# A change to a kernel

A Trainium2 kernel in raw Bass. Each change is traced through the code before it is run; then its result is given, and at the end why.

## The inputs

From the reference program:

~~~python
D_MODEL = 2048
BATCH = 1
SEQ = 256
DEPTH = 1
MIX_WIDTH = D_MODEL
ATTN_WIDTH = MIX_WIDTH // 2
REC_WIDTH = MIX_WIDTH - ATTN_WIDTH
N_ATTN_HEADS = 8
V_HEAD_DIM = ATTN_WIDTH // N_ATTN_HEADS
QK_NOPE_DIM = 128
QK_ROPE_DIM = 64
QK_HEAD_DIM = QK_NOPE_DIM + QK_ROPE_DIM
Q_LORA_RANK = 512
KV_LORA_RANK = 256
ROPE_THETA = 10000.0
Q_BLOCK = 128
N_REC_HEADS = 8
REC_HEAD_DIM = REC_WIDTH // N_REC_HEADS
CONV_WIDTH = 4
LRU_C = 8.0
N_PEER_HEADS = 8
PEER_TOPK = 16
N_KEYS = 128
N_EXPERTS = N_KEYS * N_KEYS
PEER_QUERY_DIM = 256
PEER_HALF = PEER_QUERY_DIM // 2
TOKEN_CHUNK = 128
EPS = 1e-6
OFF_CQ = 0
OFF_CKV = OFF_CQ + Q_LORA_RANK
OFF_KR = OFF_CKV + KV_LORA_RANK
OFF_XR = OFF_KR + QK_ROPE_DIM
OFF_YG = OFF_XR + REC_WIDTH
IN_COLS = OFF_YG + REC_WIDTH
DEPTH_2 = 2
GRID_W = 64
CTX_LEN = 256
D_MLSTM = D_MODEL // 2
N_MLSTM_HEADS = 4
MLSTM_HEAD_DIM = D_MLSTM // N_MLSTM_HEADS
MLSTM_CHUNK = 64
QK_CONV = 3
N_DIR = 2
D_POOL = D_MODEL - D_MLSTM
D_SGU = D_MODEL
def setup_inputs(seed=0):
    out = dict(first_inputs(seed))
    for name, value in second_inputs(seed + 1).items():
        if name != "x":
            out[name + "_2"] = value
    return out
def setup_inputs(seed=0):
    import zlib
    import numpy as np
    out = dict(_drawn_inputs(seed))
    spreads = {}
    factors = {'b_rgate': 4.877,
     'b_igate': 2.826,
     'ffn_norm_g': 7.313,
     'ctx_2': 8.0,
     'c_ctx_2': 6.251,
     'ada_b_2': 5.298,
     'conv_qk_2': 54.424,
     'b_igate_2': 64.0,
     'b_fgate_2': 3.56,
     'mh_norm_g_2': 8.0,
     'pool_scale_2': 8.0,
     'sgu_ln_g_2': 8.0,
     'sgu_ln_b_2': 45.24,
     'b_sp_2': 7.182}
    for name, (base, spread) in spreads.items():
        noise = np.random.default_rng([zlib.crc32(name.encode()), seed]).standard_normal(out[name].shape)
        drawn = base * np.exp(spread * noise) if base else spread * noise
        out[name] = __import__('jax').numpy.asarray(drawn.astype(out[name].dtype))
    for name, factor in factors.items():
        out[name] = (out[name] * factor).astype(out[name].dtype)
    return out
~~~

## The kernel

This version passes the check below. Parts that the changes do not touch are left out, as marked.

~~~python
from contextlib import ExitStack
import numpy as np
import concourse.bass as bass
from concourse import mybir
F32 = mybir.dt.float32
F32R = mybir.dt.float32r
I32 = mybir.dt.int32
U32 = mybir.dt.uint32
ALU = mybir.AluOpType
ACT = mybir.ActivationFunctionType
AX = mybir.AxisListType
P = 128
D = 2048
S = 256
TT = S // P
KD = D // P
EPS, LN_EPS = 1e-6, 1e-5
NH, DN, DR = 8, 128, 64
DQ = DN + DR
ATT = REC = 1024
QL, KVL = 512, 256
RG_C = 8.0
PH, PK, NKEY = 8, 16, 128
MH, MD = 4, 256
GRID_W = 64
POOL_WINDOWS = (2, 4, 8, 16)
PG = 256
SH = 8
ALPHA = 4.0 ** 0.25
NEG = -1.0e30
RING = 4
PIECES = 4
BANKS = 8
ROWS = 10
N_ADA = 3 * D // 512
ROW_LIST = [("u", 0, j) for j in range(P)]
ROW_LIST += [("u", 1, _j) for _j in range(P)]
ROW_LIST += [("v", _tt, _j) for _tt in range(TT) for _j in range(P)]
ROW_AT = {row: n for n, row in enumerate(ROW_LIST)}
FIRST_ROWS, FIRST_PLACES = 18, 6
def row_slot(n):
    return n % FIRST_PLACES if n < FIRST_ROWS else (n - FIRST_ROWS + FIRST_PLACES) % ROWS
ADA_ORDER = tuple(range(24))
ADA_START = (0,)
ADA_ATT = {2 * n - 1: n for n in range(1, 9)}
ADA_OUT = (9, 10)
ADA_PEER = (11, 12, 13, 14)
ADA_POST = (22, 23)
LAT = (("l_q", 0), ("l_q", 1), ("l_k", 0), ("l_k", 1), ("l_g", 0), ("l_v", 0), ("l_v", 1), ("l_u", 0), ("l_u", 1),
       ("l_o", 0), ("l_o", 1), ("l_zp", 0), ("l_zp", 1), ("l_z", 0), ("l_z", 1))
LAT_ADA = {("l_q", 0): 15, ("l_k", 0): 16, ("l_v", 0): 17, ("l_u", 0): 18, ("l_o", 0): 19, ("l_zp", 0): 20,
           ("l_z", 0): 21}
LAT_HEAD = {("l_u", 1): 0, ("l_o", 0): 1, ("l_o", 1): 2, ("l_zp", 0): 3}
LO_POOL = ("l_u", "l_o", "l_zp", "l_z")
COLS = {}
_at = 0
for _name, _n in (("mix_g", 16), ("q_g", 4), ("kv_g", 2), ("attn_g", 8), ("rec_g", 8), ("conv_w", 32),
                  ("conv_b", 8), ("b_rg", 8), ("b_ig", 8), ("lam", 8), ("conv_qk", 48), ("ada_b", 96),
                  ("b_sp", 8), ("cond", 32), ("b_i", 1), ("b_f", 1)):
    COLS[_name] = (_at, _n)
    _at += _n
NCOLS = _at
CONSTS = {}
_at = 0
for _name, _n in (("ident", 128), ("upto", 128), ("zeros", 128), ("from", 128), ("ones", 128), ("iota", 16),
                  ("freq", 32), ("sum4", 2)):
    CONSTS[_name] = (_at, _n)
    _at += _n
NCONSTS = _at
class Plan:
    def __init__(self):
        self.unit, self.slot, self.release, self.loads = {}, {}, [], []
        self.used = self.piece_used = 0
        self.lo = {"dve": 0, "pool": 0}
        self.piece, self.piece_release, self.piece_lo = {}, [], []
    def units(self, name, n):
        for i in range(n):
            self.unit[name, i] = len(self.unit)
    def gemm(self, name, chunks, slots, units, width):
        for c in range(chunks):
            for i in range(units):
                self.unit[name, c * units + i] = len(self.unit)
            for s in range(slots):
                self.slot[name, c, s] = len(self.loads)
                self.loads.append((name, c, s, width))
                if s < slots - 1:
                    self.used += 1
                    self.release.append(("used", self.used))
                else:
                    self.release.append(("unit", self.unit[name, (c + 1) * units - 1]))
# ... lines 91 to 107 left out
    def split_gemm(self, name, chunks, units):
        for c in range(chunks):
            self.split_chunk(name, c, units)
    def turn(self, c):
        self.unit["adaT", c] = len(self.unit)
    def ada(self, chunks):
        for n, c in enumerate(chunks):
            self.gemm(("ada", c), 1, 4, 1, 2048)
            if n:
                self.unit["adaT", chunks[n - 1]] = len(self.unit)
        if chunks:
            self.unit["adaT", chunks[-1]] = len(self.unit)
    def mlstm(self, h):
        for name in ("mb", "ms"):
            for i in (2 * h, 2 * h + 1):
                self.unit[name, i] = len(self.unit)
def make_plan():
    p = Plan()
    p.ada(ADA_START)
    p.units("xT", 8)
    p.gemm("in_q", 1, 4, 2, 2048)
# ... lines 129 to 136 left out
    p.units("qkT", 16)
    for step in range(2 * NH + 2):
        for name, lag in (("score", 0), ("probT", 1), ("pv", 2)):
            if 0 <= step - lag < 2 * NH:
                p.unit[name, step - lag] = len(p.unit)
        if step in ADA_ATT:
            p.ada((ADA_ATT[step],))
    p.units("rec_ss", 1)
    p.units("attT", 4)
    p.gemm("w_out", 4, 4, 2, 2048)
    p.ada(ADA_OUT)
    p.units("fT", 8)
    for c in range(4):
        p.gemm(("pq", c), 1, 4, 4, 2048)
        p.units(("psc", c), TT)
    p.ada(ADA_PEER)
    p.gemm("c_k", 2, 4, 4, 2048)
    p.gemm("c_g", 1, 1, 1, 256)
    p.gemm("c_v", 2, 4, 2, 2048)
    p.units("x2T", 8)
    for step in LAT:
        name, c = step
        if step in LAT_ADA:
            p.gemm(("ada", LAT_ADA[step]), 1, 4, 1, 2048)
        if name == "l_g":
            p.gemm("l_g", 1, 1, 1, 256)
        else:
            p.split_chunk(name, c, 4 if name in ("l_q", "l_k") else 2)
        if step in LAT_ADA:
            p.turn(LAT_ADA[step])
        if step == ("l_u", 0):
            p.units("gT", 1)
            p.mlstm(0)
        if step in LAT_HEAD:
            h = LAT_HEAD[step]
            for i in range(4):
                p.unit["mn", 4 * h + i] = len(p.unit)
            if h + 1 < MH:
                p.mlstm(h + 1)
        if step == ("l_zp", 1):
            p.units("rT", 4)
            p.units("yp", 4)
        if step == ("l_z", 0):
            for i in range(4):
                p.unit["yT", i] = len(p.unit)
# ... lines 182 to 184 left out
    p.split_gemm("w_even", 4, 2)
    p.ada(ADA_POST)
    p.units("x3T", 8)
    p.split_gemm("odd", 12, 2)
# ... lines 189 to 193 left out
def build(nc, t, out):
    plan = make_plan()
    ctx = ExitStack()
    with ctx:
        def sb(name, n, dt=F32):
            return ctx.enter_context(nc.sbuf_tensor(name, [P, n], dt))
        sems = {}
        def sem(name):
            if name not in sems:
                sems[name] = ctx.enter_context(nc.semaphore(name))
            return sems[name]
# ... lines 205 to 207 left out
        X = sb("X", TT * D)
        HT = sb("HT", KD * S)
        XN = sb("XN", TT * D)
        W = sb("W", 22336)
        base = ring_base + 4 * (RING + PIECES) * 2048
        assert nc.sbuf_base == base + 4 * (3 * 4096 + 22336)
        def over(name, words):
            return nc.alloc_sbuf_tensor_at(name, [P, KD * S], F32R, offset=base + 4 * words)\
                .ap().rearrange("p (k s) -> p k s", k=KD)
        HI = over("hi", 4096)
        LO_EVEN = over("lo_even", 12288)
        HI_Y = over("hi_y", 12288 + 16392)
        LO_Y = over("lo_y", 12288 + 10248)
        LO_ODD = over("lo_odd", 8192)
        GATE_W = nc.alloc_sbuf_tensor_at("gate_w", [P, 512], F32R, offset=base + 4 * (12288 + 10248)).ap()
        col = sb("col", NCOLS)
        cst = sb("cst", NCONSTS)
        ada = sb("ada", 2 * 48 * 2)
        stat = sb("stat", 288)
        pos = sb("pos", TT, I32)
        psum = ctx.enter_context(nc.psum_tensor("psum", [P, BANKS * 512], F32))
        def w(at, n):
            return W[:, at:at + n]
        heads_g = w(21144, 2 * DQ)
        trig = w(21568, 2 * TT * 32)
        def column(name, i=0):
            at = COLS[name][0] + i
            return col[:, at:at + 1]
        def column8(name):
            return col[:, COLS[name][0]:COLS[name][0] + 8]
        def const(name, lo=0, hi=None):
            at, n = CONSTS[name]
            return cst[:, at + lo:at + (n if hi is None else hi)]
        def st(at, n=1):
            return stat[:, at:at + n]
        IDENT = const("ident")
        ONES = const("ones")
        CAUSAL = cst[:, CONSTS["zeros"][0]:CONSTS["zeros"][0] + 256]
        FWD_MASK = cst[:, CONSTS["upto"][0]:CONSTS["upto"][0] + 256]
        BWD_MASK = CAUSAL
# ... lines 248 to 252 left out
        XR = w(0, 2072).rearrange("p (j s) -> p j s", j=8)
        GA = w(0, 2048)
        XC = w(2072, 2048)
        xc3 = XC.rearrange("p (j s) -> p j s", j=8)
        RR = w(4120, 2048)
        II = w(6168, 2048)
        YG = w(8216, 2048)
        WG = w(10264, 2048).rearrange("p (g h n) -> p g h n", g=2, h=8)
        TMP = w(10264, 2048)
        CQ = w(12312, 1024).rearrange("p (t n) -> p t n", t=TT)
        CKR = w(13336, 640).rearrange("p (t n) -> p t n", t=TT)
        CQT = w(13976, 1024).rearrange("p (k s) -> p k s", k=4)
        CKVT = w(15000, 512).rearrange("p (k s) -> p k s", k=2)
        QR = w(15512, 3072).rearrange("p (t n) -> p t n", t=TT)
        qr4 = w(15512, 3072).rearrange("p (t h n) -> p t h n", t=TT, h=NH)
        KV = X[:, :].rearrange("p (t n) -> p t n", t=TT)
        kv4 = X[:, :].rearrange("p (t h n) -> p t h n", t=TT, h=NH)
        kr4 = w(18584, 1024).rearrange("p (t h n) -> p t h n", t=TT, h=NH)
        SQ = w(19608, 1536)
        AO = w(12312, 2048).rearrange("p (t n) -> p t n", t=TT)
        SC = w(19608, 512).rearrange("p (b n) -> p b n", b=2)
        PR = w(20120, 512).rearrange("p (b n) -> p b n", b=2)
        PT = w(20632, 512).rearrange("p (b n) -> p b n", b=2)
        MIX = w(15512, 4096).rearrange("p (k s) -> p k s", k=KD)
        QT = HT[:, 0:2048].rearrange("p (h s) -> p h s", h=NH)
        KT = HT[:, 2048:4096].rearrange("p (h s) -> p h s", h=NH)
        QRT = XN[0:DR, 0:2048].rearrange("p (h s) -> p h s", h=NH)
        KRT = XN[0:DR, 2048:4096].rearrange("p (h s) -> p h s", h=NH)
        PQ = w(0, 4096).rearrange("p (k s) -> p k s", k=KD)
        KEYS = w(4096, 2048).rearrange("p (k n) -> p k n", k=KD)
        SS = w(6144, 4096).rearrange("p (t k n) -> p t k n", t=TT, k=16)
        GF = w(10240, 2048)
# ... lines 285 to 287 left out
        TOP = w(10432, 32).rearrange("p (h n) -> p h n", h=2)
        POS = w(10464, 32).bitcast(U32).rearrange("p (h n) -> p h n", h=2)
        HALF_I = w(10496, 64).bitcast(U32)
        HALF_F = w(10560, 64)
        PICK = w(10624, 64)
        CAND = w(10752, 512)
        cand4 = CAND.rearrange("p (h a b) -> p h a b", h=2, a=PK)
        cand3 = CAND.rearrange("p (h c) -> p h c", h=2)
        HOT = w(11264, 1024)
        EARLY_ROWS = nc.alloc_sbuf_tensor_at("early_rows", [P, PIECES * 2048], F32,
                                             offset=ring_base + 4 * RING * 2048).ap()
        ROW = [w(14336, 2048), w(12288, 2048)]
# ... lines 300 to 308 left out
        def row_place(n):
            slot = row_slot(n)
            return ROW[slot], sem(f"row_full{slot}"), 16 * slot_turn[n]
        def row_taken(eng, n):
            eng.wait_ge(sem("row_used"), n + 1)
        EIDX = w(21568, 256).bitcast(I32)
        PGATE = w(21824, 256)
        PACT = w(22080, 256)
        KC2 = w(16392, 2048).rearrange("p (j s) -> p j s", j=8)
        VC = w(18440, 2056).rearrange("p (t h n) -> p t h n", t=TT, h=MH)
        LIF = w(20496, 1024).rearrange("p (g s) -> p g s", g=2)
        QL2 = w(4096, 2048).rearrange("p (j s) -> p j s", j=8)
        KL2 = w(6144, 2048).rearrange("p (j s) -> p j s", j=8)
        VL = w(8192, 2056).rearrange("p (t h n) -> p t h n", t=TT, h=MH)
        DEC = [w(10248, 1024).rearrange("p (k s) -> p k s", k=4),
               w(11272, 1024).rearrange("p (k s) -> p k s", k=4)]
        GROWS = w(12296, 2048).rearrange("p (g s) -> p g s", g=4)
        ZP = w(12296, 2048).rearrange("p (t n) -> p t n", t=TT)
        OG = w(14344, 2048).rearrange("p (t n) -> p t n", t=TT)
        ZT = [w(14344 + 1024 * c, 1024).rearrange("p (t n) -> p t n", t=TT) for c in range(2)]
        UP = XN[:, 0:2048].rearrange("p (t n) -> p t n", t=TT)
        HM = XN[:, 2048:4096].rearrange("p (t n) -> p t n", t=TT)
        POOLW = w(4096, 2048).rearrange("p (k n) -> p k n", k=8)
        RT = w(6144, 2048).rearrange("p (k s) -> p k s", k=8)
        PSC = w(8192, 1024)
        MHG = w(9216, 1024)
        WHOLE_Y = w(4096, 2048).rearrange("p (b n) -> p b n", b=4)
        GBC = w(0, 2048)
        LNB = w(2048, 2048)
        LNG = w(6144, 2048)
        WHOLE = w(8192, 2048).rearrange("p (b n) -> p b n", b=4)
# ... lines 340 to 342 left out
        SLG = w(12288, 2048)
        SLB = w(14336, 2048)
        WSP = w(16384, 1024).rearrange("p (h n) -> p h n", h=SH)
        GBC1 = w(4096, 2048)
        LNG1 = w(17408, 2048)
        LNB1 = w(19456, 2048)
        ada_v = ada[:, :].rearrange("p (l k c) -> p l k c", l=2, k=48)
        POOLC = w(21568, 512)
        cond_s = sb("cond_s", 64)
        ADAROW = sb("adarow", 512)[:, :]
        def bank(key):
            b = plan.unit[key] % BANKS
            return psum[:, 512 * b:512 * b + 512]
        def wait_unit(eng, key):
            u = plan.unit[key]
            eng.wait_ge(sem(f"bank_full{u % BANKS}"), u // BANKS + 1)
        def give(ins, key):
            u = plan.unit[key]
            ins.then_inc(sem(f"bank_free{u % BANKS}"), 1)
        def gave(eng, key):
            u = plan.unit[key]
            eng.wait_ge(sem(f"bank_free{u % BANKS}"), u // BANKS + 1)
        def chain(eng, name):
            count = [0]
            def seq(ins):
                count[0] += 1
                ins.then_inc(sem(name), 1)
                eng.wait_ge(sem(name), count[0])
            return seq
# ... lines 372 to 396 left out
        def _(pool):
            nc.gpsimd.memset(cond_s[:, 32:64], 0.0).then_inc(sem("cond_zero"), 1)
            nc.gpsimd.memset(XR[:, :, 0:3], 0.0).then_inc(sem("padded"), 1)
            for n, (table, tt, j) in enumerate(ROW_LIST):
                if table == "u" and j % 32 == 0:
                    pool.wait_ge(sem(f"idx_ready{tt}"), j // 32 + 1)
                if slot_before[n] is not None:
                    row_taken(pool, slot_before[n])
                elif row_slot(n) == 6:
# ... lines 406 to 416 left out
            def whole_lo(name, hi, lo, whole, units):
                for i in units:
                    n = i // 2
                    pool.wait_ge(sem(name + "_act"), n + 1)
                    nc.gpsimd.tensor_tensor(lo[:, 2 * i:2 * i + 2, :],
                                            whole[:, n % 2, :].rearrange("p (a s) -> p a s", a=2),
                                            hi[:, 2 * i:2 * i + 2, :], ALU.subtract).then_inc(sem(name + "_pool"), 1)
            whole_lo("x2T", HI, LO_EVEN, WHOLE, range(0, 8, 2))
            for name, c in LAT:
                if name in LO_POOL:
                    for j in range(8):
# ... lines 428 to 438 left out
        def _(pe):
            def open_unit(key):
                u = plan.unit[key]
                if u >= BANKS:
                    pe.wait_ge(sem(f"bank_free{u % BANKS}"), u // BANKS)
                return bank(key)
            def close(ins, key):
                ins.then_inc(sem(f"bank_full{plan.unit[key] % BANKS}"), 1)
            def slot_of(name, c, s):
                n = plan.slot[name, c, s]
                pe.wait_ge(sem(f"slot_full{n % RING}"), 16 * (n // RING + 1))
                return ring[:, 2048 * (n % RING):2048 * (n % RING) + 2048]
# ... lines 451 to 465 left out
            def feature_gemm(name, chunks, rhs):
                for c in range(chunks):
                    o = [open_unit((name, 4 * c + m4)) for m4 in range(4)]
                    for s in range(4):
                        sl = slot_of(name, c, s)
                        for kk in range(4):
                            k = 4 * s + kk
                            for m4 in range(4):
                                m = nc.tensor.matmul(o[m4][:, 0:S], sl[:, kk * 512 + m4 * P:kk * 512 + m4 * P + P],
                                                     rhs[:, k, :], start=(k == 0), stop=(k == KD - 1))
                                if k == KD - 1:
                                    close(m, (name, 4 * c + m4))
                        if s < 3:
                            m.then_inc(sem("slot_used"), 1)
            def split_chunk(name, c, hi, lo, features, later=None):
                n_units = 4 if features else 2
                o = [open_unit((name, n_units * c + i)) for i in range(n_units)]
                for j in range(8):
                    n = plan.piece[name, c, j]
                    eng, count = plan.piece_lo[n]
                    pe.wait_ge(sem("lo_" + eng), count)
                    if j == 4 and later is not None:
                        wait_split(later, 4)
                    pc = split[:, 2048 * (n % PIECES):2048 * (n % PIECES) + 2048]
                    for kk in range(2):
                        k = 2 * j + kk
                        whi, wlo = pc[:, 512 * kk:512 * kk + 512], pc[:, 1024 + 512 * kk:1536 + 512 * kk]
                        for i in range(n_units):
# ... lines 494 to 500 left out
                            for b, (lhs, rhs) in enumerate(terms):
                                m = nc.tensor.matmul(dst, lhs, rhs, start=(k == 0 and b == 0),
                                                     stop=(k == KD - 1 and b == 2))
                            if k == KD - 1:
                                close(m, (name, n_units * c + i))
                    if j < 7:
                        m.then_inc(sem("piece_used"), 1)
            def split_gemm(name, chunks, lo):
                for c in range(chunks):
                    split_chunk(name, c, HI, lo, False)
            def ada_chunk(c):
                name = ("ada", c)
                if c == 0:
                    pe.wait_ge(sem("cond_ready"), 1)
# ... lines 515 to 523 left out
            def ada_turn(c):
                pe.wait_ge(sem("adarow_ready"), ADA_ORDER.index(c) + 1)
                o = open_unit(("adaT", c))
                for a in range(4):
                    m = nc.tensor.matmul(o[:, 2 * a:2 * a + 2], ADAROW[:, a * P:(a + 1) * P], const("sum4"),
                                         start=True, stop=True)
                close(m, ("adaT", c))
            def ada_group(chunks):
                for n, c in enumerate(chunks):
                    ada_chunk(c)
                    if n:
                        ada_turn(chunks[n - 1])
                if chunks:
                    ada_turn(chunks[-1])
            def gate_gemm(name, rhs):
                sl = slot_of(name, 0, 0)
                o = open_unit((name, 0))
                for g in range(2):
                    for k in range(KD):
                        m = nc.tensor.matmul(o[0:8, g * S:g * S + S], sl[:, k * 16 + 8 * g:k * 16 + 8 * g + 8],
                                             rhs[:, k, :], start=(k == 0), stop=(k == KD - 1))
                close(m, (name, 0))
            def split_gates(name, lo):
                pe.wait_ge(sem("gate_w_lo"), 1)
                o = open_unit((name, 0))
                for g in range(2):
                    for k in range(KD):
                        a = k * 16 + 8 * g
                        for b, (wt, x_) in enumerate(((GATE_W[:, a:a + 8], HI), (GATE_W[:, a:a + 8], lo),
                                                      (GATE_W[:, 256 + a:264 + a], HI))):
                            m = nc.tensor.matmul(o[0:8, g * S:g * S + S], wt, x_[:, k, :],
                                                 start=(k == 0 and b == 0), stop=(k == KD - 1 and b == 2))
                close(m, (name, 0))
            def transposes(name, tiles, src, first=0):
                for i in range(first, tiles // 2):
                    o = open_unit((name, i))
                    for kk in range(2):
                        for tt in range(TT):
                            m = nc.tensor.transpose(o[:, kk * S + tt * P:kk * S + (tt + 1) * P],
                                                    src(2 * i + kk, tt), IDENT)
                    close(m, (name, i))
            def wait_split(name, n=4):
                pe.wait_ge(sem(name + "_act"), n)
                pe.wait_ge(sem(name + "_pool"), n)
                pe.wait_ge(sem(name + "_dve"), n)
            def wait_T(name):
                pe.wait_ge(sem(name + "_act"), 4)
                pe.wait_ge(sem(name + "_dve"), 4)
            pe.wait_ge(sem("const_loaded"), 16)
            ada_group(ADA_START)
            pe.wait_ge(sem("xn_ready"), TT)
            transposes("xT", KD, lambda k, tt: xn3[:, tt, k * P:(k + 1) * P])
# ... lines 576 to 604 left out
            for step in range(2 * NH + 2):
# ... lines 606 to 629 left out
                if step in ADA_ATT:
                    ada_group((ADA_ATT[step],))
            pe.wait_ge(sem("rec_sq"), 1)
            o = open_unit(("rec_ss", 0))
# ... lines 634 to 640 left out
            token_gemm("w_out", 4, MIX)
            ada_group(ADA_OUT)
            pe.wait_ge(sem("fn_ready"), TT)
            transposes("fT", KD, lambda k, tt: xn3[:, tt, k * P:(k + 1) * P])
            wait_T("fT")
            pe.wait_ge(sem("keys_loaded"), 16)
            for c in range(4):
                feature_gemm(("pq", c), 1, ht)
                pe.wait_ge(sem("pq_ready"), 4 * c + 4)
                for tt in range(TT):
                    o = open_unit((("psc", c), tt))
                    for a in range(4):
                        k = 4 * c + a
                        m = nc.tensor.matmul(o[:, a * P:(a + 1) * P], PQ[:, k, tt * P:(tt + 1) * P], KEYS[:, k, :],
                                             start=True, stop=True)
                    close(m, (("psc", c), tt))
            ada_group(ADA_PEER)
            pe.wait_ge(sem("ctx_ready"), KD)
            feature_gemm("c_k", 2, ht)
            gate_gemm("c_g", ht)
            token_gemm("c_v", 2, ht)
            pe.wait_ge(sem("xlat_ready"), TT)
            transposes("x2T", KD, lambda k, tt: x3[:, tt, k * P:(k + 1) * P])
            ada_chunk(LAT_ADA[LAT[0]])
            wait_split("x2T")
            def latent_chunk(name, c):
                ada = LAT_ADA.get((name, c))
                if ada is not None and (name, c) != LAT[0]:
                    ada_chunk(ada)
                if name == "l_g":
                    split_gates("l_g", LO_EVEN)
                else:
                    split_chunk(name, c, HI, LO_EVEN, name in ("l_q", "l_k"))
                if ada is not None:
                    ada_turn(ada)
            def m_scores(h):
                for n in (2 * h, 2 * h + 1):
# ... lines 678 to 689 left out
            def m_head(h):
                for d in range(2):
                    pe.wait_ge(sem("prob2_ready"), 2 * h + d + 1)
                    for tt in range(TT):
                        key = ("mn", 4 * h + 2 * d + tt)
                        o = open_unit(key)
                        tiles = [0, 1] + ([2, 3] if (tt == 1) == (d == 0) else [2 + tt])
                        for n, kt in enumerate(tiles):
                            v = VC[:, kt, h, :] if kt < 2 else VL[:, kt - 2, h, :]
                            m = nc.tensor.matmul(o[:, 0:MD + 1], DEC[d][:, kt, tt * P:(tt + 1) * P], v,
                                                 start=(n == 0), stop=(n == len(tiles) - 1))
                        close(m, key)
            def gate_rows(name, layer):
                for i in range(4):
                    o = open_unit((name, i))
                    for a in range(4):
                        k = 32 + 4 * i + a
                        m = nc.tensor.matmul(o[:, a * P:(a + 1) * P],
                                             ada_v[:, layer, k, 0:1].to_broadcast([P, P]), IDENT,
                                             start=True, stop=True)
                    close(m, (name, i))
            y_src = lambda k, tt: UP[:, tt, k * P:(k + 1) * P] if k < 8 else HM[:, tt, (k - 8) * P:(k - 7) * P]
            for name, c in LAT[:8]:
                latent_chunk(name, c)
            pe.wait_ge(sem("rows_ready"), 1)
# ... lines 715 to 725 left out
            m_scores(0)
            for name, c in LAT[8:12]:
                latent_chunk(name, c)
                h = LAT_HEAD[name, c]
                m_head(h)
                if h + 1 < MH:
                    m_scores(h + 1)
            latent_chunk("l_zp", 1)
            pe.wait_ge(sem("poolc_loaded"), 16)
            pe.wait_ge(sem("up_ready"), 1)
# ... lines 736 to 745 left out
            for i in range(4):
                tt, pair = i // 2, i % 2
                o = open_unit(("yp", i))
                for a in range(2):
                    g = 2 * pair + a
                    for dd in range(2):
                        m = nc.tensor.matmul(o[:, a * PG:(a + 1) * PG], RT[:, 2 * g + dd, tt * P:(tt + 1) * P],
                                             POOLW[:, 2 * g + dd, :], start=(dd == 0), stop=(dd == 1))
                close(m, ("yp", i))
            latent_chunk("l_z", 0)
            pe.wait_ge(sem("yp_ready"), 1)
            transposes("yT", 8, y_src)
            latent_chunk("l_z", 1)
            pe.wait_ge(sem("ym_ready"), 1)
            transposes("yT", KD, y_src, first=4)
            pe.wait_ge(sem("ada0_ready"), 1)
            gate_rows("gb0", 0)
            wait_split("yT", 2)
            for c in range(4):
                split_chunk("w_even", c, HI_Y, LO_Y, False, later="yT" if c == 0 else None)
            ada_group(ADA_POST)
            pe.wait_ge(sem("x3_ready"), 2 * TT)
            transposes("x3T", KD, lambda k, tt: x3[:, tt, k * P:(k + 1) * P])
            wait_split("x3T")
            split_gemm("odd", 12, LO_ODD)
            pe.wait_ge(sem("wsp_loaded"), 16)
            pe.wait_ge(sem("v3_ready"), TT)
            for i in range(8):
                tt, pair = i // 4, i % 4
                o = open_unit(("sp", i))
                for a in range(2):
# ... lines 777 to 787 left out
        def _(act):
            seq = chain(act, "act_done")
            A = nc.scalar.activation
            def evac_T(name, dst, scale=None, bias=None):
                for i in range(0, 8, 2):
                    wait_unit(act, (name, i))
                    src = bank((name, i))
                    for kk in range(2):
                        k = 2 * i + kk
                        kw = {}
                        if scale is not None:
                            kw["scale"] = scale(k)
                        if bias is not None:
                            kw["bias"] = bias(k)
                        m = A(dst[:, k, :], src[:, kk * S:kk * S + S], ACT.Identity, **kw)
# ... lines 803 to 807 left out
            def split_T(name, scale=None, bias=None, hi=HI, whole=WHOLE, units=range(0, 8, 2)):
                for i in units:
# ... lines 810 to 814 left out
                    for kk in range(2):
                        k = 2 * i + kk
                        kw = {}
                        if scale is not None:
                            kw["scale"] = scale(k)
                        if bias is not None:
                            kw["bias"] = bias(k)
                        m = A(tmp[:, kk * S:kk * S + S], src[:, kk * S:kk * S + S], ACT.Identity, **kw)
# ... lines 823 to 828 left out
            def split_hi(name, c, first=0, last=8):
                for j in range(first, last):
                    n = plan.piece[name, c, j]
                    slot = plan.slot[name, c, j // 2]
                    if j % 2 == 0:
                        act.wait_ge(sem(f"slot_full{slot % RING}"), 16 * (slot // RING + 1))
                    if n >= PIECES:
                        kind, value = plan.piece_release[n - PIECES]
                        if kind == "piece":
                            act.wait_ge(sem("piece_used"), value)
                        else:
                            act.wait_ge(sem(f"bank_full{value % BANKS}"), value // BANKS + 1)
                    at = 2048 * (slot % RING) + 1024 * (j % 2)
                    A(split[:, 2048 * (n % PIECES):2048 * (n % PIECES) + 1024], ring[:, at:at + 1024], ACT.Copy)\
                        .then_inc(sem("hi_ready"), 1)
# ... lines 844 to 848 left out
            def ada_rows(c):
                key = (("ada", c), 0)
                wait_unit(act, key)
                n = ADA_ORDER.index(c)
                if n:
                    wait_unit(act, ("adaT", ADA_ORDER[n - 1]))
                m = A(ADAROW, bank(key), ACT.Copy)
                give(m, key)
                gave(act, key)
                act.sem_inc(sem("adarow_ready"), 1)
            def ada_columns(c):
                key = ("adaT", c)
                wait_unit(act, key)
                l, at = c // N_ADA, 4 * (c % N_ADA)
                for a in range(4):
                    m = A(ada_v[:, l, at + a, :], bank(key)[:, 2 * a:2 * a + 2], ACT.Identity,
                          bias=column("ada_b", 48 * l + at + a))
                    if a < 3:
                        m.then_inc(sem("ada_tiles"), 1)
                give(m, key)
            def ada_group(chunks):
                for n, c in enumerate(chunks):
                    ada_rows(c)
                    if n:
                        ada_columns(chunks[n - 1])
                if chunks:
                    ada_columns(chunks[-1])
            act.wait_ge(sem("cols_loaded"), 16)
            act.wait_ge(sem("cond_zero"), 1)
# ... lines 878 to 881 left out
            act.wait_ge(sem("ada_bias"), 2)
            ada_group(ADA_START)
            evac_T("xT", ht, scale=lambda k: column("mix_g", k))
            for name, n, dst, s0 in (("in_q", QL, CQ, 4), ("in_kv", KVL, CKR, 6)):
# ... lines 886 to 934 left out
            def exps(i):
                nk = P * (i % 2 + 1)
                act.wait_ge(sem("score_ready"), i + 1)
                if i >= 2:
                    wait_unit(act, ("probT", i - 2))
                A(PR[:, i % 2, 0:nk], SC[:, i % 2, 0:nk], ACT.Exp, bias=st(64 + i),
                  accum_out=st(80 + i)).then_inc(sem("prob_ready"), 1)
            def prob_T(i):
                nk = P * (i % 2 + 1)
                wait_unit(act, ("probT", i))
                m = A(PT[:, i % 2, 0:nk], bank(("probT", i))[:, 0:nk], ACT.Copy)
                give(m, ("probT", i))
                gave(act, ("probT", i))
                act.sem_inc(sem("probT_ready"), 1)
            def att_out(i):
                act.wait_ge(sem("recip_ready"), i + 1)
                wait_unit(act, ("pv", i))
                m = A(AO[:, i % 2, (i // 2) * P:(i // 2 + 1) * P], bank(("pv", i))[:, 0:P], ACT.Copy, scale=st(80 + i))
                give(m, ("pv", i))
            for step in range(2 * NH + 2):
# ... lines 955 to 957 left out
                if step in ADA_ATT:
                    ada_group((ADA_ATT[step],))
            for i in (2 * NH - 2, 2 * NH - 1):
                gave(act, ("pv", i))
# ... lines 962 to 968 left out
            act.dma_start(w(4096, 2048), t["keys"]).then_inc(sem("keys_loaded"), 16)
            ada_group(ADA_OUT)
            for tt in range(TT):
                act.wait_ge(sem("x1_ready"), 7 + tt)
# ... lines 973 to 980 left out
                    gave(act, key)
                    act.sem_inc(sem("pq_ready"), 1)
                for tt in range(TT):
                    key = (("psc", c), tt)
                    wait_unit(act, key)
                    m = A(SS[:, tt, 4 * c:4 * c + 4, :], bank(key), ACT.Copy)
                    give(m, key)
                    gave(act, key)
                    act.sem_inc(sem("psc_ready"), 1)
            wait_unit(act, (("pq", 3), 3))
            act.dma_start(HT[:, :], t["ctxT"]).then_inc(sem("ctx_loaded"), 16)
            def gate_exp(tt):
                act.wait_ge(sem("topd_ready"), tt + 1)
                A(PGATE[:, tt * P:(tt + 1) * P], PGATE[:, tt * P:(tt + 1) * P], ACT.Exp).then_inc(sem("tope_ready"), 1)
            gate_exp(0)
            ada_group(ADA_PEER)
            for c in ADA_PEER:
                gave(act, ("adaT", c))
            act.sem_inc(sem("ada0_ready"), 1)
            act.wait_ge(sem("ctx_loaded"), 16)
            for k in range(KD):
                m = A(ht[:, k, :], ht[:, k, :], ACT.Identity, scale=ada_v[:, 0, 16 + k, 1:2], bias=ada_v[:, 0, k, 1:2])
                m.then_inc(sem("ctx_ready"), 1)
            def gate_evac(name, at):
                wait_unit(act, (name, 0))
                o = bank((name, 0))
                seq(A(LIF[0:8, 0, at:at + S], o[0:8, 0:S], ACT.Identity, bias=column("b_i")[0:8, :]))
                m = A(LIF[0:8, 1, at:at + S], o[0:8, S:2 * S], ACT.Identity, bias=column("b_f")[0:8, :])
                give(m, (name, 0))
                gave(act, (name, 0))
            gate_evac("c_g", 0)
            def value_evac(name, dst):
                for i in range(4):
                    c, tt = i // 2, i % 2
                    wait_unit(act, (name, i))
                    m = A(dst[:, tt, 2 * c:2 * c + 2, 0:MD], bank((name, i)).rearrange("p (a s) -> p a s", a=2), ACT.Copy)
                    give(m, (name, i))
                gave(act, (name, 3))
# ... lines 1019 to 1028 left out
            def ln_squares(n, x, junk):
                act.wait_ge(sem("ln_mean"), n)
                for tt in range(TT):
                    if tt:
                        act.wait_ge(sem("ln_squares"), 2 * n - 1)
                    A(junk, x[:, tt, :], ACT.Square, bias=st(280 + tt), accum_out=st(282 + tt))\
                        .then_inc(sem("ln_squares"), 1)
            def value_chunk(c):
                for i in (2 * c, 2 * c + 1):
                    wait_unit(act, ("l_v", i))
                    m = A(VL[:, i % 2, 2 * c:2 * c + 2, 0:MD], bank(("l_v", i)).rearrange("p (a s) -> p a s", a=2),
                          ACT.Copy)
                    give(m, ("l_v", i))
                    gave(act, ("l_v", i))
                if c == 1:
                    act.sem_inc(sem("vl_ready"), 1)
            def lat_evac(dst, name, f, ready):
                def evac(c):
                    for i in (2 * c, 2 * c + 1):
                        wait_unit(act, (name, i))
                        m = A(dst[:, i % 2, 512 * c:512 * c + 512], bank((name, i)), f)
                        give(m, (name, i))
                        gave(act, (name, i))
                    if c == 1:
                        act.sem_inc(sem(ready), 1)
                return evac
            def gate_rows_l(c):
                gate_evac("l_g", S)
                seq(A(GROWS[0:8, 0, :], LIF[0:8, 1, :], ACT.Abs))
                seq(A(GROWS[0:8, 0, :], GROWS[0:8, 0, :], ACT.Exp, scale=-1.0))
                A(GROWS[0:8, 1, :], GROWS[0:8, 0, :], ACT.Ln, bias=1.0).then_inc(sem("fgate_ln"), 1)
            def conv_silu(dst, count):
                act.wait_ge(sem("conv_ready"), count)
                A(dst, dst, ACT.Silu).then_inc(sem("convs_done"), 1)
            def dec_exps(h):
                for n in (2 * h, 2 * h + 1):
                    act.wait_ge(sem("dec_ready"), n + 1)
                    A(DEC[n % 2], DEC[n % 2], ACT.Exp).then_inc(sem("decay_exp"), 1)
            def z_chunk(c):
                for i in (2 * c, 2 * c + 1):
                    wait_unit(act, ("l_z", i))
                    if i == 0:
                        act.wait_ge(sem("og_used"), 1)
                    m = A(ZT[c][:, i % 2, :], bank(("l_z", i)), ACT.Silu)
                    give(m, ("l_z", i))
                    gave(act, ("l_z", i))
                act.sem_inc(sem("zt_ready"), 1)
            def latent_hi(name, c, evac=None):
                at = LAT.index((name, c))
                before = LAT_ADA.get(LAT[at - 1]) if at else None
                if name == "l_g":
                    slot = plan.slot["l_g", 0, 0]
                    act.wait_ge(sem(f"slot_full{slot % RING}"), 16 * (slot // RING + 1))
                    A(GATE_W[:, 0:256], ring[:, 2048 * (slot % RING):2048 * (slot % RING) + 256], ACT.Copy)\
                        .then_inc(sem("gate_w_hi"), 1)
                else:
                    split_hi(name, c, 0, 4)
                if before is not None:
                    ada_columns(before)
                if evac is not None:
                    evac(LAT[at - 1][1])
                if (name, c) in LAT_ADA:
                    ada_rows(LAT_ADA[name, c])
                if name != "l_g":
                    split_hi(name, c, 4, 8)
            l_u = lat_evac(UP, "l_u", ACT.Copy, "up_ready")
            l_o = lat_evac(OG, "l_o", ACT.Sigmoid, "og_ready")
            l_zp = lat_evac(ZP, "l_zp", ACT.Silu, "zp_ready")
            latent_hi("l_q", 0)
            latent_hi("l_q", 1)
            latent_hi("l_k", 0)
            conv_silu(QL2, 16)
            latent_hi("l_k", 1)
            latent_hi("l_g", 0)
            latent_hi("l_v", 0)
            gate_rows_l(0)
            conv_silu(KL2, 24)
            latent_hi("l_v", 1, value_chunk)
            latent_hi("l_u", 0, value_chunk)
            act.wait_ge(sem("guard_sum"), 1)
            A(GROWS[0:8, 0:2, 0:S], GROWS[0:8, 0:2, S:2 * S], ACT.Exp, scale=-1.0).then_inc(sem("rows_ready"), 1)
            latent_hi("l_u", 1, l_u)
            dec_exps(0)
            l_u(1)
            latent_hi("l_o", 0)
            dec_exps(1)
            l_o(0)
            latent_hi("l_o", 1)
            dec_exps(2)
            l_o(1)
            latent_hi("l_zp", 0)
            dec_exps(3)
            wait_unit(act, ("ms", 7))
# ... lines 1122 to 1124 left out
            act.dma_start(PSC, t["pool_s"].to_broadcast([P, 1024])).then_inc(sem("psc_loaded"), 16)
            l_zp(0)
            latent_hi("l_zp", 1)
            l_zp(1)
            for i in range(4):
                wait_unit(act, ("rT", i))
# ... lines 1131 to 1133 left out
                act.sem_inc(sem("rT_ready"), 1)
            latent_hi("l_z", 0)
            latent_hi("l_z", 1, z_chunk)
            split_T("yT", hi=HI_Y, whole=WHOLE_Y, units=(0, 2))
            z_chunk(1)
# ... lines 1139 to 1150 left out
            ln_squares(1, x3, w(12328, 2048))
            ada_group(ADA_POST)
            for c in (20, 21) + ADA_POST:
                gave(act, ("adaT", c))
            act.sem_inc(sem("ada1_ready"), 1)
            act.wait_ge(sem("x3_ready"), 2 * TT)
# ... lines 1157 to 1197 left out
        def _(dve):
            seq = chain(dve, "dve_done")
            V = nc.vector
            TS, STT, TT_ = V.tensor_scalar, V.scalar_tensor_tensor, V.tensor_tensor
            def rstd(dst, src, n, eps):
                m = dst.shape[1]
                v, t_, y = st(240, m), st(248, m), st(256, m)
                seq(TS(v, src, 1.0 / n, eps, ALU.mult, ALU.add))
                seq(V.tensor_single_scalar(y.bitcast(I32), v.bitcast(I32), 1, ALU.logical_shift_right))
                seq(TS(y.bitcast(I32), y.bitcast(I32), -1.0, 1597463007.0, ALU.mult, ALU.add))
                seq(TS(v, v, -0.5, None, ALU.mult))
                for step in range(3):
                    seq(TT_(t_, y, y, ALU.mult))
                    seq(TT_(t_, t_, v, ALU.mult))
                    seq(STT(y if step < 2 else dst, t_, 1.5, y, ALU.add, ALU.mult))
            def evac_T(name, dst, scale=None, bias=None):
                for i in range(1, 8, 2):
                    wait_unit(dve, (name, i))
                    src = bank((name, i))
                    for kk in range(2):
                        k = 2 * i + kk
                        part = src[:, kk * S:kk * S + S]
                        if bias is not None:
                            m = TS(dst[:, k, :], part, scale(k), bias(k), ALU.mult, ALU.add)
                        elif scale is not None:
                            m = TS(dst[:, k, :], part, scale(k), None, ALU.mult)
                        else:
# ... lines 1225 to 1230 left out
            def split_T(name, lo, scale=None, bias=None, hi=HI, whole=WHOLE, units=range(1, 8, 2)):
                for i in units:
# ... lines 1233 to 1235 left out
                    for kk in range(2):
                        k = 2 * i + kk
                        part, o = src[:, kk * S:kk * S + S], tmp[:, kk * S:kk * S + S]
                        if scale is not None:
                            m = TS(o, part, scale(k), bias(k), ALU.mult, ALU.add)
                        else:
# ... lines 1242 to 1250 left out
            def split_lo(name, c, first=0, last=8):
                for j in range(first, last):
                    n = plan.piece[name, c, j]
                    slot = plan.slot[name, c, j // 2]
                    dve.wait_ge(sem("hi_ready"), n + 1)
                    at = 2048 * (slot % RING) + 1024 * (j % 2)
                    to = 2048 * (n % PIECES)
                    TT_(split[:, to + 1024:to + 2048], ring[:, at:at + 1024], split[:, to:to + 1024], ALU.subtract)\
                        .then_inc(sem("lo_dve"), 1)
# ... lines 1260 to 1277 left out
            MAGIC = 12582912.0
# ... lines 1279 to 1336 left out
            def wide(ap, n):
                return ap.unsqueeze(2).to_broadcast([P, NH, n])
            def over_heads(ap, n):
                return ap.unsqueeze(1).to_broadcast([P, NH, n])
            def rotate(z, tt):
                c, s = over_heads(cos[:, tt, :], 32), over_heads(sin[:, tt, :], 32)
                a, b = z[:, :, 0:32], z[:, :, 32:64]
                TT_(tmp[0], a, c, ALU.mult).then_inc(sem("rot"), 1)
                TT_(tmp[1], b, s, ALU.mult).then_inc(sem("rot"), 1)
                TT_(tmp[2], a, s, ALU.mult).then_inc(sem("rot"), 1)
                seq(TT_(tmp[3], b, c, ALU.mult))
                seq(TT_(a, tmp[0], tmp[1], ALU.subtract))
                seq(TT_(b, tmp[2], tmp[3], ALU.add))
# ... lines 1350 to 1456 left out
            def post(ins):
                issued[0] += 1
                ins.then_inc(sem("top_done"), 1)
                return issued[0]
# ... lines 1461 to 1508 left out
            def gates(tt):
                pg = PGATE[:, tt * P:(tt + 1) * P].rearrange("p (h n) -> p h n", h=PH)
                dve.wait_ge(sem("tope_ready"), tt + 1)
                seq(V.tensor_reduce(st(96, 8), pg, AX.X, ALU.add))
                seq(V.reciprocal(st(96, 8), st(96, 8)))
                seq(TT_(pg, pg, st(96, 8).unsqueeze(2).to_broadcast([P, PH, PK]), ALU.mult))
            def dots(tt, first, last):
                for j in range(first, last):
                    row, full, value = row_place(ROW_AT["u", tt, j])
                    dve.wait_ge(full, value)
                    c = tt * P + j
                    V.tensor_tensor_reduce(out=row, in0=row, in1=xn3[:, tt, :], scale=1.0,
                                           scalar=0.0, op0=ALU.mult, op1=ALU.add, accum_out=PACT[:, c:c + 1])\
                        .then_inc(sem("row_used"), 1)
            def dots_done(n):
                dve.wait_ge(sem("row_used"), n)
                dve.sem_inc(sem("dots_ready"), 1)
            def conv_unit(name, i, dst, c0):
                wait_unit(dve, (name, i))
                x_, y = bank((name, i))[:, 0:S], dst[:, i, :]
                seq(TS(y, x_, column("conv_qk", 16 + c0 + i), None, ALU.mult))
                seq(STT(y[:, 1:S], x_[:, 0:S - 1], column("conv_qk", c0 + i), y[:, 1:S], ALU.mult, ALU.add))
                m = STT(y[:, 0:S - 1], x_[:, 1:S], column("conv_qk", 32 + c0 + i), y[:, 0:S - 1], ALU.mult, ALU.add)
                give(m, (name, i))
                gave(dve, (name, i))
                dve.sem_inc(sem("conv_ready"), 1)
# ... lines 1535 to 1554 left out
            for tt in range(TT):
# ... lines 1556 to 1566 left out
                dve.sem_inc(sem("xlat_ready"), 1)
            dve.wait_ge(sem("ada0_ready"), 1)
            split_T("x2T", LO_EVEN, scale=lambda k: ada_v[:, 0, 16 + k, 0:1], bias=lambda k: ada_v[:, 0, k, 0:1])
            def lo_and_conv(name, c, units):
                split_lo(name, c, 0, 3)
                for args in units[0:2]:
                    conv_unit(*args)
                split_lo(name, c, 3, 5)
                for args in units[2:4]:
                    conv_unit(*args)
                split_lo(name, c, 5, 8)
            split_lo("l_q", 0)
            lo_and_conv("l_q", 1, [("l_q", i, QL2, 0) for i in range(4)])
            lo_and_conv("l_k", 0, [("l_q", i, QL2, 0) for i in range(4, 8)])
# ... lines 1581 to 1626 left out
            def key_scale(h, d, kt):
                at = 104 + 16 * kt + 8 * d + 4 * d + h
                return stat[:, at:at + 1]
            def guard(h, d, tt):
                at = 104 + 64 + 16 * tt + 8 * d + 4 * d + h
                return stat[:, at:at + 1]
# ... lines 1633 to 1700 left out
            def heads(ap):
                return ap.rearrange("p (h n) -> p h n", h=MH)
            def all_of(ap, n):
                return ap.unsqueeze(2).to_broadcast([P, MH, n])
# ... lines 1705 to 1760 left out
            def ln_means():
                seq(V.tensor_reduce(st(280, 2), st(264, 8).rearrange("p (t c) -> p t c", t=2), AX.X, ALU.add))
                TS(st(280, 2), st(280, 2), -1.0 / D, None, ALU.mult).then_inc(sem("ln_mean"), 1)
                ln[0] += 1
                dve.wait_ge(sem("ln_mean"), ln[0])
            def ln_deviations():
                dve.wait_ge(sem("ln_squares"), 2 * ln[0])
                rstd(st(282, 2), st(282, 2), D, LN_EPS)
# ... lines 1769 to 1805 left out
def column_major(v):
    return v.reshape(-1, P).T
def slots(w_, width, per):
    k, n = w_.shape
    tiles = k // P
    a = w_.reshape(tiles // per, per, P, n // width, width).transpose(3, 0, 2, 1, 4)
    return np.ascontiguousarray(a).reshape(n // width, tiles // per, P, per * width)
# ... lines 1813 to 1815 left out
    after = np.where(p[:, None] >= p[None, :], 0.0, NEG)
# ... lines 1817 to 1828 left out
def kernel(**i):
# ... lines 1830 to 1871 left out
    def on_rows(v):
        col_ = np.zeros((P, 1), np.float32)
        col_[0:8, 0] = v.reshape(8)
        return col_
# ... lines 1876 to 1886 left out
    t = {k[3:]: nc.dram_tensor(k, v.shape, mybir.dt.from_np(v.dtype), kind="ExternalInput").ap()
# ... lines 1888 to 1890 left out
    out = nc.dram_tensor("out", (S, D), F32, kind="ExternalOutput").ap()
# ... lines 1892 to 1894 left out
~~~

## The check

Each version is built for the chip and then run in the instruction-level simulator with its race detector on. The run must end, and the outputs must be finite and agree with the reference within bounds. A version can fail by a data race, a semaphore race, a deadlock, NaN or inf, wrong values, a read of memory that it has not written, or a refusal by the build. The simulator fills memory that was never written with NaN and refuses most reads of bytes that still belong to an earlier tile.

## Change 1, to the kernel above

~~~diff
--- before.py
+++ after.py
@@ -44,12 +44,11 @@
 ADA_START = (0,)
 ADA_ATT = {2 * n - 1: n for n in range(1, 9)}
 ADA_OUT = (9, 10)
-ADA_PEER = (11, 12, 13, 14)
 ADA_POST = (22, 23)
 LAT = (("l_q", 0), ("l_q", 1), ("l_k", 0), ("l_k", 1), ("l_g", 0), ("l_v", 0), ("l_v", 1), ("l_u", 0), ("l_u", 1),
        ("l_o", 0), ("l_o", 1), ("l_zp", 0), ("l_zp", 1), ("l_z", 0), ("l_z", 1))
-LAT_ADA = {("l_q", 0): 15, ("l_k", 0): 16, ("l_v", 0): 17, ("l_u", 0): 18, ("l_o", 0): 19, ("l_zp", 0): 20,
-           ("l_z", 0): 21}
+LAT_ADA = {("l_q", 0): 11, ("l_q", 1): 12, ("l_k", 0): 13, ("l_k", 1): 14, ("l_v", 0): 15, ("l_v", 1): 16,
+           ("l_u", 0): 17, ("l_o", 0): 18, ("l_o", 1): 19, ("l_zp", 0): 20, ("l_z", 0): 21}
 LAT_HEAD = {("l_u", 1): 0, ("l_o", 0): 1, ("l_o", 1): 2, ("l_zp", 0): 3}
 LO_POOL = ("l_u", "l_o", "l_zp", "l_z")
 COLS = {}
@@ -149,7 +148,6 @@
     for c in range(4):
         p.gemm(("pq", c), 1, 4, 4, 2048)
         p.units(("psc", c), TT)
-    p.ada(ADA_PEER)
     p.gemm("c_k", 2, 4, 4, 2048)
     p.gemm("c_g", 1, 1, 1, 256)
     p.gemm("c_v", 2, 4, 2, 2048)
@@ -654,7 +652,6 @@
                         m = nc.tensor.matmul(o[:, a * P:(a + 1) * P], PQ[:, k, tt * P:(tt + 1) * P], KEYS[:, k, :],
                                              start=True, stop=True)
                     close(m, (("psc", c), tt))
-            ada_group(ADA_PEER)
             pe.wait_ge(sem("ctx_ready"), KD)
             feature_gemm("c_k", 2, ht)
             gate_gemm("c_g", ht)
@@ -758,7 +755,7 @@
             latent_chunk("l_z", 1)
             pe.wait_ge(sem("ym_ready"), 1)
             transposes("yT", KD, y_src, first=4)
-            pe.wait_ge(sem("ada0_ready"), 1)
+            pe.wait_ge(sem("gate0_ready"), 1)
             gate_rows("gb0", 0)
             wait_split("yT", 2)
             for c in range(4):
@@ -993,8 +990,7 @@
                 act.wait_ge(sem("topd_ready"), tt + 1)
                 A(PGATE[:, tt * P:(tt + 1) * P], PGATE[:, tt * P:(tt + 1) * P], ACT.Exp).then_inc(sem("tope_ready"), 1)
             gate_exp(0)
-            ada_group(ADA_PEER)
-            for c in ADA_PEER:
+            for c in ADA_OUT:
                 gave(act, ("adaT", c))
             act.sem_inc(sem("ada0_ready"), 1)
             act.wait_ge(sem("ctx_loaded"), 16)
@@ -1091,11 +1087,15 @@
                     ada_rows(LAT_ADA[name, c])
                 if name != "l_g":
                     split_hi(name, c, 4, 8)
+            def gate_columns():
+                gave(act, ("adaT", 11))
+                act.sem_inc(sem("gate0_ready"), 1)
             l_u = lat_evac(UP, "l_u", ACT.Copy, "up_ready")
             l_o = lat_evac(OG, "l_o", ACT.Sigmoid, "og_ready")
             l_zp = lat_evac(ZP, "l_zp", ACT.Silu, "zp_ready")
             latent_hi("l_q", 0)
             latent_hi("l_q", 1)
+            gate_columns()
             latent_hi("l_k", 0)
             conv_silu(QL2, 16)
             latent_hi("l_k", 1)
~~~

### Trace

1. The hunks in order.
 - `ADA_PEER` is removed. `LAT_ADA` now maps (l_q,0)→11, (l_q,1)→12, (l_k,0)→13, (l_k,1)→14, (l_v,0)→15, (l_v,1)→16, (l_u,0)→17, (l_o,0)→18, (l_o,1)→19, (l_zp,0)→20, (l_z,0)→21. This moves units, banks and ring slots.
 - `make_plan` drops `p.ada(ADA_PEER)`.
 - PE drops `ada_group(ADA_PEER)`.
 - PE waits for `gate0_ready` before `gate_rows("gb0", 0)`.
 - ACT drops its PEER group, and `ada0_ready` now follows `gave` of chunks 9 and 10.
 - ACT gains `gate_columns()` after `latent_hi("l_q", 1)`.

2. Is every chunk still computed once and in the order that `ADA_ORDER.index(c)` needs? The sequence is 0, then 1..8 (`ADA_ATT`), 9, 10, then 11..21 along LAT, then 22, 23. `adarow_ready` for chunk c is awaited at c+1, and `ada_rows` raises it by one per chunk in that order. The counts match.

3. Does an early `ada0_ready` expose unwritten columns? `N_ADA` is 3·2048/512 = 12, so `at = 4*(c % 12)`. The context affine and the x2T split read layer 0, k 0..31, which are chunks 0..7. Those precede 9 and 10 on ACT. `gate_rows` reads k 32..47, chunks 8..11. Chunk 11's columns are written inside `latent_hi("l_q", 1)` through `before`, and `gate_columns` waits on its bank before it raises `gate0_ready`. Layer 1 starts at chunk 12 and ends under `ada1_ready`. The data side holds.

4. Bank numbering through the start of LAT, counting ada11 as unit 0: l_q0 1-4, adaT11 5, ada12 6, l_q1 7-10, adaT12 11, ada13 12, l_k0 13-16, adaT13 17, ada14 18, l_k1 19-22, adaT14 23, l_g 24. `open_unit` for u needs u−8 given back.
 - l_q1 (7-10) needs units −1..2. Units 1 and 2 are freed by the first two `conv_unit` calls of `lo_and_conv("l_q", 1, ...)`, after three lo pieces, which do not need PE to have opened l_q1.
 - l_k0 (13-16) needs adaT11, ada12 and l_q units 4 and 5. The first two are given in `latent_hi("l_q", 1)`, the others by the convolutions after three lo pieces of l_k0.
 - Nothing circular shows here.

5. Middle trip: ada15 25, l_v0 26-27, adaT15 28, ada16 29, l_v1 30-31, adaT16 32, ada17 33, l_u0 34-35, adaT17 36. Unit 27 needs unit 19 (l_k 4). DVE's convolutions for l_k 4..7 lie in left-out lines, so their place stays open. Unit 33 needs ada15, given by `ada_rows(15)`. Units 34 and 35 need l_v0, given by `value_chunk(0)`. No cycle follows from printed lines.

6. Next, ACT's order inside `latent_hi` matters. It runs `split_hi(name, c, 0, 4)`, and only then `ada_columns(before)`, which frees the previous step's adaT bank. What does the first half of `split_hi` need? It waits `slot_full` for the step's slots 0 and 1. If the step has its own ada chunk, the loads are ada s0..s3, then step s0..s3, and with RING = 4 the step's slot 0 reuses the ada chunk's slot 0. That slot's release is `("used", ...)`, raised by PE in `ada_chunk`. So the first half needs PE to have reached this step's `ada_chunk`.
 In l_q1, l_k0, l_k1, l_v1 and l_u0, PE goes directly from `ada_turn` to that `ada_chunk`, with no work in between.

7. At l_o that is different. PE's loop over `LAT[8:12]` runs `latent_chunk`, then `m_head(h)`, then `m_scores(h + 1)`. For (l_o,0), h is 1. The plan after adaT18 at unit x is:
 - x+1..x+4: `mn` 4..7;
 - `mlstm(2)`: mb4 x+5, mb5 x+6, ms4 x+7, ms5 x+8;
 - then ada19 x+9, l_o1 x+10 and x+11.
 By the count begun in step 4, x is 55, ms5 is 63 and ada19 is 64. Unit ms5 falls in adaT18's bank, and `open_unit` waits for adaT18's `bank_free`. The body of `m_scores` is partly left out, but `m_head` opens only `mn`, and the plan puts mb and ms of head 2 before ada19, so the ms5 wait precedes `ada_chunk(19)`.

8. Who frees adaT18? Only `ada_columns(18)`, through `give(m, key)`. ACT reaches it in `latent_hi("l_o", 1)`, where `before` is `LAT_ADA[("l_o", 0)]` = 18, after `split_hi("l_o", 1, 0, 4)`.

9. Following the cycle:
 - ACT in `split_hi("l_o", 1, 0, 4)` waits for `slot_full` of l_o1 slot 0.
 - That load needs ada19 slot 0 released by PE in `ada_chunk(19)`.
 - PE issues `ada_chunk(19)` only after `m_scores(2)`.
 - `m_scores(2)` waits to open ms5 on `bank_free` of adaT18.
 - That increment comes from ACT, behind the stalled `split_hi`.
 Each engine's wait lies ahead of what the other needs in program order, so no timing breaks it.

10. Could the older version have had the same cycle, which would show a misreading? There (l_o,1) has no ada entry. Its loads follow l_o0's directly, and l_o0's ring slots are released by the ACT/Pool splitting of l_o0's pieces and PE's work on them, all before `m_head(1)`. `split_hi("l_o", 1, 0, 4)` then completes, its piece slots being released by l_o0's end, and `ada_columns` frees the bank for ms5. At (l_zp,0), which did have an ada chunk, the step before it had no adaT, so ms7 did not wait on one. The old placement avoids exactly this pairing.

11. The remaining place: (l_o,1) to (l_zp,0) now repeats the pattern. adaT19 is unit 67, ms7 is unit 75, and ada20 follows it. `ada_columns(19)` sits behind `split_hi("l_zp", 0, 0, 4)`, which needs ada20's slots. It is a second cycle, never reached. (l_u,1) has no ada, so the step into l_o0 is clean: ada18 at 52 needs mn unit 44, and adaT17 was freed in `latent_hi("l_u", 1)`.

12. Weighing: the values and column coverage hold, and no unordered access was found. The cycle among ACT, the ring loader and PE at l_o1 is certain on every schedule and comes before any output. The forecast is that the kernel hangs there.

Verdict before the run: it deadlocks (chance of passing: 4 in 100).

### Result

The version deadlocked.

~~~text
DeadlockException: Deadlock detected!
simulate(): machine quiescent with 33 timeline(s) still parked — deadlock:
  core 0 I-10665: parked on SemWait { wait: SyncWait { sync_type: semaphore, id: 102, ant_name: Some("slot_full1"), wait_mode: sem_ge_imm, wait_value: Some(800), wait_reg: None }, receive_overhead_ns: 4 }
  core 0 I-14882: parked on SemWait { wait: SyncWait { sync_type: semaphore, id: 233, ant_name: Some("decay_exp"), wait_mode: sem_ge_imm, wait_value: Some(5), wait_reg: None }, receive_overhead_ns: 11 }
  core 0 I-2802: parked on SemWait { wait: SyncWait { sync_type: semaphore, id: 135, ant_name: Some("hi_ready"), wait_mode: sem_ge_imm, wait_value: Some(73), wait_reg: None }, receive_overhead_ns: 35 }
[cut]
~~~

## Trying a fix

Steps 7 to 9 found it. `hi_ready` at 73 is the first piece of `("l_o", 1)`, since nine split steps of eight pieces precede it; `decay_exp` at 5 awaits `dec_exps(2)`; `slot_full1` at 800 is likely ACT's wait for that step's slot. Step 11's second cycle needs the same cure.

~~~diff
--- before.py
+++ after.py
@@ -1073,4 +1073,7 @@
                 at = LAT.index((name, c))
                 before = LAT_ADA.get(LAT[at - 1]) if at else None
+                if before is not None and LAT[at - 1] in LAT_HEAD and (name, c) in LAT_ADA:
+                    ada_columns(before)
+                    before = None
                 if name == "l_g":
                     slot = plan.slot["l_g", 0, 0]
~~~

ACT now frees adaT18 and adaT19 before waiting for slots behind ada19 and ada20, so ms5 and ms7 can open. Each turn follows pieces ACT has already split; it additionally needs mn3 or mn7 released, likely by DVE without those new slots. Units and counts stay unchanged, and from ada20 on they match the older numbering. The main risk is the left-out order of DVE's head work, though the older `("l_zp", 0)` step shows a similar dependence working. Chance of passing: 88 in 100.

The patched version passed the check.

The run confirms that the order in `latent_hi` was the fault and that no later one stops this version, which was not run on a chip. The patch cures the cycle and keeps every chunk where the change put it. At `("l_o", 1)` and `("l_zp", 0)` it gives up splitting the first four pieces before the previous turn's columns. Its share at `("l_zp", 0)` was not tested alone, and DVE's release of mn3 and mn7 was guessed from left-out lines.

## Why change 1 failed

The deciding rule comes from the code: an engine has to free a PSUM bank before it waits for a load whose ring slot the other engine releases only after reopening that bank. Before the change (l_o,1) had no ada chunk, so its slots did not depend on PE passing `m_scores(2)`. The cycle follows program order and not timing, so a chip would hang too (not run).

The trace in hindsight. The forecast was right. Steps 7 to 9 decided it, and they hold.

Step 7 rested on the partly left-out `m_scores`, using the plan's order; the patched version, which moves only `ada_columns`, supports it. Step 5 left open where DVE's convolutions for l_k 4 to 7 stand; the failing run got past that point. The second cycle, of step 11, was not reached in that run. In the patched version (l_zp,0) takes the early path as well, since (l_o,1) is in `LAT_HEAD` and (l_zp,0) is in `LAT_ADA`.

To carry over. When a change moves weight chunks among steps that share a rotating PSUM bank and a load ring, recount the units and check that each engine frees the old bank before it waits for a load whose slot the other engine releases only after reopening that bank.
